# A change to a kernel

A Trainium2 kernel in Tile for eight cores. Each change is traced through the code before it is run; then its result is given, and at the end why.

## The inputs

From the reference program:

~~~python
D_MODEL = 1024
BATCH = 1
SEQ = 1024
DEPTH = 1
ATTN_WIDTH = 512
N_HEADS = 8
HEAD_DIM = 64
N_KV_GROUPS = 2
HEADS_PER_GROUP = N_HEADS // N_KV_GROUPS
KV_WIDTH = N_KV_GROUPS * HEAD_DIM
CMP_LEN = 32
CMP_STRIDE = 16
CMP_HIDDEN = 256
SEL_BLOCK = 64
SEL_TOPN = 16
WINDOW = 512
Q_BLOCK = 64
N_BRANCH = 3
ROPE_THETA = 10000.0
SSM_WIDTH = D_MODEL - ATTN_WIDTH
SSM_GROUP = 16
SSM_GROUPS = SSM_WIDTH // SSM_GROUP
SSM_STATE = 64
SSM_CHUNK = 128
DT_MIN = 1e-3
DT_MAX = 1e-1
EPS = 1e-6
IN_WIDTH = ATTN_WIDTH + 6 * KV_WIDTH + ATTN_WIDTH + N_BRANCH * N_HEADS + 2 * SSM_WIDTH
kernel_name = "hymba_nsa_s5_hybrid"
~~~

The reference program's inputs, by name, type and shape, before any split over the cores:

~~~text
x: bfloat16 [1, 1024, 1024]
c: bfloat16 [1, 1024]
w_ada: bfloat16 [1, 1024, 3072]
b_ada: bfloat16 [1, 3072]
norm_g: bfloat16 [1, 1024]
w_in: bfloat16 [1, 1024, 2840]
q_norm_g: bfloat16 [1, 64]
k_cmp_norm_g: bfloat16 [1, 64]
k_slc_norm_g: bfloat16 [1, 64]
k_win_norm_g: bfloat16 [1, 64]
cmp_pos_k: bfloat16 [1, 32, 64]
cmp_pos_v: bfloat16 [1, 32, 64]
cmp_w1_k: bfloat16 [1, 2048, 256]
cmp_w2_k: bfloat16 [1, 256, 64]
cmp_w1_v: bfloat16 [1, 2048, 256]
cmp_w2_v: bfloat16 [1, 256, 64]
ssm_a_re: bfloat16 [1, 32, 64]
ssm_a_im: bfloat16 [1, 32, 64]
ssm_log_dt: bfloat16 [1, 32]
ssm_b_re: bfloat16 [1, 32, 64, 16]
ssm_b_im: bfloat16 [1, 32, 64, 16]
ssm_c_re: bfloat16 [1, 32, 16, 64]
ssm_c_im: bfloat16 [1, 32, 16, 64]
ssm_d: bfloat16 [1, 512]
glu_w: bfloat16 [1, 512, 512]
glu_b: bfloat16 [1, 512]
w_out: bfloat16 [1, 1024, 1024]
~~~

## The kernel

This version passes the check below. Parts that the changes do not touch are left out, as marked.

~~~python
import math
import ml_dtypes
import numpy as np
import concourse.bass as bass
import concourse.tile as tile
from concourse import mybir
BF = mybir.dt.bfloat16
HF = mybir.dt.float16
F32 = mybir.dt.float32
I32 = mybir.dt.int32
A = mybir.ActivationFunctionType
ALU = mybir.AluOpType
# ... lines 13 to 15 left out
TWO_PI = 6.2831850
# ... lines 17 to 31 left out
def _tables():
# ... lines 33 to 39 left out
    ident = np.eye(128)
# ... lines 41 to 46 left out
def _bc(ap, axis, shape):
    return ap.unsqueeze(axis).to_broadcast(shape)
def kernel(tc, ins, outs):
# ... lines 50 to 52 left out
    ident_t = nc.inline_tensor(ident_np, name="ident_t")
    masks_t = nc.inline_tensor(masks_np, name="masks_t")
    rope_t = nc.inline_tensor(rope_np, name="rope_t")
    pid = nc.sync.partition_id()
    V, G, S_, PE = nc.vector, nc.gpsimd, nc.scalar, nc.tensor
# ... lines 58 to 62 left out
    ):
        def T(shape, dt, name, tag=None):
            return sb.tile(shape, dt, name=name, tag=tag or name)
        def MM(shape, dt, name):
            return pp.tile(shape, dt, name=name, tag="mm", bufs=2)
        def S1(shape, dt, name):
            return pp.tile(shape, dt, name=name, tag="s1", bufs=2)
        def S2(shape, dt, name):
            return pp.tile(shape, dt, name=name, tag="s2", bufs=2)
        def OO(shape, dt, name):
            return pp.tile(shape, dt, name=name, tag="oo", bufs=2)
        modall = T([128, 8, 3], F32, "modall")
        KQ = T([128, 8, 3, 128], HF, "KQ")
# ... lines 76 to 81 left out
        coll = tc.collective(
            replica_groups=[list(range(8))],
            shared_outs=[modall[:], KQ[:], RAW[:], VG[:], UN[:], YR[:], AR[:], OG[:]],
            sems=11,
        )
        with coll as cc, tc.manual_schedule(
            engines={ET.PE, ET.Activation, ET.DVE, ET.Pool, ET.SP}
        ):
            sem = list(cc.sems)
            def a2a(i, dst, src, pat, **kw):
                cc.remote_dma_broadcast_einops(dst, src, remote_sem=sem[i], rearrange=pat, **kw)
                return cc.last_trigger
            ld = nc.sync.dma_start
            def gated(after, **kw):
# ... lines 96 to 121 stand in the diff
            ld(out=rope[:].unsqueeze(1), in_=rope_t[:].rearrange("(n r) f -> n r f", r=8)[:, bass.ds(pid, 1), :])
            g3 = T([128, 3, 64], BF, "g3")
            ld(out=g3[:, 0], in_=ins["q_norm_g"][0:1, :].to_broadcast([128, 64]))
            ld(out=g3[:, 1], in_=ins["k_slc_norm_g"][0:1, :].to_broadcast([128, 64]))
            ld(out=g3[:, 2], in_=ins["k_win_norm_g"][0:1, :].to_broadcast([128, 64]))
            win = ins["w_in"][0].rearrange("(k p) c -> p k c", p=128)
            w_qk = T([128, 8, 1024], BF, "w_qk")
# ... lines 129 to 131 left out
            bre = T([128, 2, 16], BF, "bre")
            bim = T([128, 2, 16], BF, "bim")
            cn = T([16, 2, 4, 64], BF, "cn")
# ... lines 135 to 142 stand in the diff
                ld(out=bre[:], in_=ins["ssm_b_re"][0].rearrange("(q a) p c -> (a p) q c", a=2))
                ld(out=bim[:], in_=ins["ssm_b_im"][0].rearrange("(q a) p c -> (a p) q c", a=2))
                ld(out=cn[:, 0], in_=ins["ssm_c_re"][0].rearrange("g c p -> c g p"))
                ld(out=cn[:, 1], in_=ins["ssm_c_im"][0].rearrange("g c p -> c g p"))
                for k in range(0, 8, 4):
                    ld(out=w_u[:, k:k + 4, :], in_=win[:, k:k + 4, 1792:2328])
                ld(out=w_raw[:], in_=win[:, :, 512:768])
                ld(out=masks[:], in_=masks_t[:])
                for v, nm in enumerate(("k", "v")):
                    ld(out=posn[:, v], in_=ins["cmp_pos_" + nm][0].rearrange("(h l) d -> l h d", h=2))
                for k in range(8):
                    ld(out=dcol[16 * k:16 * k + 16, :], in_=ins["ssm_d"][0].rearrange("(g c) -> c g", c=16))
                ld(out=w_z[:, 0:4, 0:512], in_=win[:, 0:4, 1280:1792])
            one = T([1, 128], BF, "one")
# ... lines 157 to 159 left out
            zrow = T([1, 264], BF, "zrow")
            V.memset(zrow[:], 0.0)
            ones16 = T([128, 128], HF, "ones16")
            V.memset(ones16[:], 1.0)
            mhalf = T([128, 16], F32, "mhalf")
# ... lines 165 to 170 left out
            KR = T([128, 2, 8, 128], HF, "KR")
# ... lines 172 to 181 left out
            def pow_rsqrt(dst, src, scale, eps, P, n, name):
                t = T([P, n], F32, "pw" + name)
                G.tensor_scalar(out=t[:], in0=src, scalar1=scale, scalar2=eps, op0=ALU.mult, op1=ALU.add)
                G.tensor_tensor(out=dst, in0=t[:], in1=mhalf[0:P, 0:n], op=ALU.pow)
            def cmul(dr, di, ar_, ai_, br_, bi_, shape, tag, eng, nbi=None):
# ... lines 187 to 193 left out
                eng.tensor_tensor(out=tc_[:], in0=ar_, in1=bi_ if nbi is None else nbi, op=ALU.mult)
                eng.tensor_tensor(out=td[:], in0=ai_, in1=br_, op=ALU.mult)
                eng.tensor_tensor(out=di, in0=tc_[:], in1=td[:], op=ALU.add if nbi is None else ALU.subtract)
            L = T([128, 2, 2, 16], F32, "L")
# ... lines 198 to 200 left out
            WB = T([128, 2, 2, 128], BF, "WB")
            TT = T([128, 4, 128], BF, "TT")
            sh5 = [128, 2, 8, 16]
# ... lines 204 to 209 stand in the diff
                nr = T([128, 2], F32, "nr")
                G.tensor_scalar(out=nr[:], in0=L[:, 0, :, 6], scalar1=-1.0, scalar2=None, op0=ALU.add)
                ni = L[:, 1, :, 6]
                t1 = T([128, 2], F32, "t1")
                t2 = T([128, 2], F32, "t2")
                den = T([128, 2], F32, "den")
                G.tensor_tensor(out=t1[:], in0=are[:], in1=are[:], op=ALU.mult)
                G.tensor_tensor(out=t2[:], in0=aim[:], in1=aim[:], op=ALU.mult)
# ... lines 218 to 223 stand in the diff
                G.tensor_tensor(out=t2[:], in0=ni, in1=aim[:], op=ALU.mult)
                G.tensor_tensor(out=t1[:], in0=t1[:], in1=t2[:], op=ALU.add)
                G.tensor_tensor(out=fr[:], in0=t1[:], in1=rden[:], op=ALU.mult)
                G.tensor_tensor(out=t1[:], in0=ni, in1=are[:], op=ALU.mult)
                G.tensor_tensor(out=t2[:], in0=nr[:], in1=aim[:], op=ALU.mult)
                G.tensor_tensor(out=t1[:], in0=t1[:], in1=t2[:], op=ALU.subtract)
                G.tensor_tensor(out=fi[:], in0=t1[:], in1=rden[:], op=ALU.mult)
                cmul(bb[:, 0], bb[:, 1], _bc(fr[:], 2, [128, 2, 16]), _bc(fi[:], 2, [128, 2, 16]), bre[:], bim[:],
                     [128, 2, 16], "bbm", G)
            def ssm_ge():
                cmul(GE[:, 0, :, 0:8], GE[:, 1, :, 0:8],
                     _bc(L[:, 0, :, 0:8], 3, sh5), _bc(L[:, 1, :, 0:8], 3, sh5),
                     _bc(bb[:, 0], 2, sh5), _bc(bb[:, 1], 2, sh5), sh5, "ge", V)
            def ssm_zero():
                G.memset(CT[:].rearrange("p i q a c -> p (i q a c)"), 0.0)
                G.memset(CL[:].rearrange("p i q a j c -> p (i q a j c)"), 0.0)
                G.memset(GE[:].rearrange("p a q m c -> p (a q) (m c)")[:, :, 128:240], 0.0)
            def ssm_par2():
                ps_c = MM([128, 4, 16], BF, "ps_c")
                for ri in range(2):
                    for q in range(2):
                        PE.transpose(ps_c[:, 2 * ri + q], cn[:, ri, 2 * q:2 * q + 2].rearrange("c g p -> c (g p)"),
                                     ident[0:16, 0:16])
# ... lines 247 to 253 left out
                for ri in range(2):
                    for q in range(2):
                        PE.transpose(ps_w[:, 2 * ri + q], GE[:, ri, q, 0:8].rearrange("p m c -> p (m c)"), ident[:])
                S_.activation(WB[:].rearrange("p a q f -> p (a q) f"), ps_w[:], A.Copy)
            def ssm_par3():
                ps_t = MM([128, 4, 128], F32, "ps_t")
                for q in range(2):
                    for a in range(2):
                        g = 2 * q + a
                        for j in range(8):
                            for ri in range(2):
                                PE.matmul(ps_t[:, g, 16 * j:16 * j + 16],
# ... lines 266 to 272 stand in the diff
            def ssm_cl():
                f = [T(sh5, F32, f"cl{x}", f"cm{x}") for x in "abcd"]
                Lr, Li = _bc(L[:, 0, :, 8:16], 3, sh5), _bc(L[:, 1, :, 8:16], 3, sh5)
                Cr, Ci = _bc(CC[:, 0], 2, sh5), _bc(CC[:, 1], 2, sh5)
                G.tensor_tensor(out=f[0][:], in0=Lr, in1=Cr, op=ALU.mult)
                G.tensor_tensor(out=f[1][:], in0=Li, in1=Ci, op=ALU.mult)
                G.tensor_tensor(out=f[2][:], in0=Lr, in1=CC2[:].unsqueeze(2).to_broadcast(sh5), op=ALU.mult)
# ... lines 280 to 284 left out
            ch = T([128, 8], F32, "ch")
            V.tensor_scalar(out=ch[:], in0=c8[:], scalar1=0.5, scalar2=None, op0=ALU.mult)
            cth = T([128, 8], F32, "cth")
# ... lines 288 to 293 stand in the diff
            V.tensor_tensor(out=ard[:], in0=are[:], in1=dtt[:], op=ALU.mult)
            mag = T([128, 2, 16], F32, "mag")
            V.tensor_tensor(out=mag[:], in0=_bc(ard[:], 2, [128, 2, 16]), in1=_bc(tau[:], 1, [128, 2, 16]), op=ALU.mult)
            S_.activation(mag[:], mag[:], A.Exp)
            dummy = T([128, 2], F32, "dummy")
            trn = T([128, 2], F32, "trn")
            V.scalar_tensor_tensor(out=trn[:], in0=aim[:], scalar=1.0 / (2.0 * math.pi), in1=dtt[:],
                                   op0=ALU.mult, op1=ALU.mult)
            def frac(dst, src, tmp, eng):
                eng.tensor_scalar(out=tmp, in0=src, scalar1=MAGIC, scalar2=MAGIC, op0=ALU.add, op1=ALU.subtract)
# ... lines 304 to 307 left out
            frac(f1[:], trn[:], tf1[:], V)
            an = T([128, 2, 2, 16], F32, "an")
            V.tensor_tensor(out=an[:, 1], in0=_bc(f1[:], 2, [128, 2, 16]), in1=_bc(tau[:], 1, [128, 2, 16]), op=ALU.mult)
# ... lines 311 to 343 stand in the diff
            ar = T([128, 2, 2, 128], F32, "ar")
            V.tensor_tensor(out=ar[:, 1], in0=_bc(f8[:], 2, [128, 2, 128]), in1=_bc(nn[:], 1, [128, 2, 128]), op=ALU.mult)
# ... lines 346 to 353 stand in the diff
            CG = T([128, 3, 64], F32, "CG")
            G.tensor_tensor(out=CG[:], in0=gf[:], in1=_bc(rope[:, 0:64], 1, [128, 3, 64]), op=ALU.mult)
# ... lines 356 to 362 stand in the diff
            for k in range(8):
                if k % 2:
                    S_.activation(hT[:, k], ps_x[1][:, k // 2], A.Identity, scale=s1[:, k:k + 1], bias=mod[:, k:k + 1])
# ... lines 366 to 374 stand in the diff
            ps_kv = S1([128, 512], F32, "ps_kv")
            for k in range(8):
                PE.matmul(ps_kv[:], hT[:, k], w_qk[:, k, 512:1024], start=(k == 0), stop=(k == 7))
            ps_u = MM([128, 512], F32, "ps_u")
            ps_g = MM([128, 24], F32, "ps_g")
# ... lines 380 to 386 left out
            S_.activation(sq[:].rearrange("p h d -> p (h d)"), ps_q[:], A.Square)
            sk = T([128, 4, 64], F32, "sk", "f1_")
            S_.activation(sk[:].rearrange("p (b h) d -> p b (h d)", b=2), kv4[:, :, 0], A.Square)
            S_.activation(dummy[:, 1:2], mhalf[:, 0:1], A.Exp)
            tq = T([128, 8, 64], F32, "tq", "f2")
            V.tensor_tensor(out=tq[:], in0=q3, in1=_bc(CG[:, 0], 1, [128, 8, 64]), op=ALU.mult)
# ... lines 393 to 395 left out
            pow_rsqrt(hr[:, 0:8], hs[:, 0:8], 1.0, 64e-6, 128, 8, "q")
            uq = T([128, 8, 64], F32, "uq", "f3")
            V.tensor_tensor(out=uq[:, :, 0:32], in0=q3[:, :, 32:64], in1=_bc(SG[:, 0, 0:32], 1, [128, 8, 32]), op=ALU.mult)
# ... lines 399 to 404 stand in the diff
            V.tensor_tensor(out=QB[:, :, 0], in0=q3, in1=_bc(hr[:, 0:8], 2, [128, 8, 64]), op=ALU.mult)
            for b in range(2):
                for g in range(2):
                    S_.activation(VS[:, 4 * g:4 * g + 4, 65 * b:65 * b + 64],
                                  _bc(kv4[:, b, 1, 64 * g:64 * g + 64], 1, [128, 4, 64]), A.Copy)
            gth = T([128, 24], F32, "gth")
            S_.activation(gth[:], ps_g[:], A.Tanh, scale=0.5)
            US = T([128, 8, 64], BF, "US")
            S_.activation(US[:].rearrange("p s f -> p (s f)"), ps_u[:], A.Copy)
# ... lines 414 to 458 left out
            cc.wait_inc(sem[1], 16, acquire=[KQ[:, :, 0]])
            cc.wait_inc(sem[2], 16, acquire=[KQ[64:128, :, 1:3]])
            cc.wait_inc(sem[3], 16, acquire=[UN[:]])
            cc.wait_inc(sem[4], 16, acquire=[VG[:]])
            cc.wait_inc(sem[5], 32, acquire=[RAW[:]])
# ... lines 464 to 469 left out
            for v, nm in enumerate(("k", "v")):
                ld(out=w2[:, v], in_=ins["cmp_w2_" + nm][0].rearrange("(h p) d -> p h d", p=128))
            gkc = T([64, 64], BF, "gkc")
            ld(out=gkc[:], in_=ins["k_cmp_norm_g"][0:1, :].to_broadcast([64, 64]))
            gkq = T([64, 64], F32, "gkq")
            ld(out=w_z[:, :, 512:1024], in_=win[:, :, 2328:2840])
            glub = T([1, 512], BF, "glub")
            ld(out=glub[:], in_=ins["glu_b"][:, :])
            gluw = T([128, 4, 512], BF, "gluw", "wada")
            ld(out=gluw[:], in_=ins["glu_w"][0].rearrange("(k p) c -> p k c", p=128))
            wout = T([128, 8, 1024], BF, "wout", "w_qk")
# ... lines 481 to 510 stand in the diff
                V.tensor_tensor(out=f[2][:], in0=ps_v[:, 1], in1=ROT[:, 0], op=ALU.mult)
                V.tensor_tensor(out=f[3][:], in0=ps_v[:, 0], in1=ROT[:, 1], op=ALU.mult)
                wr = T([128, 2, 128], F32, "wr")
# ... lines 514 to 537 stand in the diff
                        g = 2 * q + a
                        PE.matmul(ps_y[:, g], X[:, g], TT[:, g], start=True, stop=False)
                        for ri in range(2):
                            PE.matmul(ps_y[:, g], SB[:, ri, q], CL[:, ri, q, a].rearrange("p j c -> p (j c)"),
                                      start=False, stop=(ri == 1))
# ... lines 543 to 556 stand in the diff
                                           op0=ALU.add, op1=ALU.mult)
                a2a(6, YR[:], YS[:].rearrange("p j g c -> p j (g c)"), "R p S f -> S p R f")
                cc.wait_inc(sem[6], 16, acquire=[YR[:]])
            cmask, emask, mcmp = masks[:, 0:128], masks[:, 128:256], masks[:, 256:768]
            mx = T([128, 2, 2, 8], F32, "mx")
            HL = T([128, 2, 8, 2], HF, "HL")
            QP = T([64, 8, 128], HF, "QP")
            def relay():
# ... lines 565 to 573 stand in the diff
            def k0_of(b, qt):
                return 0 if b == 0 else max(0, qt - 4)
            def row_max(b, qt, half=0):
# ... lines 577 to 585 left out
                S = S1([128, 512], F32, f"S{b}_{qt}_{half}")
# ... lines 587 to 616 left out
            obank = {}
            def exps(b, q0, i):
                S = S2([128, 512], F32, f"T{b}{q0}_{i}")
# ... lines 620 to 636 left out
                P = rot.tile([128, 512], BF, name=f"P{b}{q0}_{i}", tag="P", bufs=4)
# ... lines 638 to 653 left out
            def combine(o, q0, gate, first, lastg):
                qs = slice(q0, q0 + 4)
                rc = rot.tile([128, 4], F32, name=f"rc{q0}{gate}", tag="rc")
                if gate == 0:
                    V.tensor_scalar(out=rc[:], in0=o[:, :, 64], scalar1=1e-30, scalar2=None, op0=ALU.max)
                    V.reciprocal(rc[:], rc[:])
                else:
                    V.reciprocal(rc[:], o[:, :, 64])
                cf = rot.tile([128, 4], F32, name=f"cf{q0}{gate}", tag="cf")
                V.tensor_tensor(out=cf[:], in0=rc[:], in1=VG[:, qs, 130 + gate], op=ALU.mult)
                dst = acc[:, qs]
                if not first:
                    t = rot.tile([128, 4, 64], F32, name=f"ot{q0}{gate}", tag="ot")
                    dst = t[:]
                V.tensor_tensor(out=dst, in0=o[:, :, 0:64], in1=_bc(cf[:], 2, [128, 4, 64]), op=ALU.mult)
# ... lines 669 to 687 stand in the diff
                V.tensor_tensor(out=hx[:], in0=ps_h[:], in1=hb[:].to_broadcast([128, 4, 64]), op=ALU.add)
                h2 = T([128, 4, 64], F32, "h2")
# ... lines 690 to 703 stand in the diff
                        PE.matmul(ps_kc[:, v], hg[:, 2 * v + h], w2[:, v, h], start=(h == 0), stop=(h == 1))
                vc = T([64, 65], BF, "vc")
                V.memset(vc[:, 64:65], 1.0)
                kq = T([64, 64], F32, "kq")
                kss = T([64, 1], F32, "kss")
# ... lines 709 to 730 stand in the diff
                sc = T([128, 8, 64], F32, "sc", "f2")
# ... lines 732 to 778 stand in the diff
                S_.activation(mT[:, 4:8], ps_mt[:], A.Copy)
            def p1_hi(b):
                return [lambda qt=qt, h=h: row_max(b, qt, h) for qt in (7, 6, 5, 4) for h in range(2)]
            def p1_lo(b):
                return [lambda qt=qt: row_max(b, qt) for qt in (3, 2, 1, 0)]
            def p2(b, q0):
                todo, prev = [], []
                def step(i):
                    new = (b, q0, i, *exps(b, q0, i))
                    if prev:
                        pv(*prev.pop())
                    prev.append(new)
                n = len(PACK[b, q0])
# ... lines 792 to 830 stand in the diff
                cb = slice(512 * b, 512 * b + 512)
                for k in range(4, 8):
# ... lines 833 to 835 left out
            ps_mt = MM([128, 4, 128], BF, "ps_mt0")
            for k in range(4):
                PE.transpose(ps_mt[:, k], MX[:, 128 * k:128 * k + 128], ident[:])
            V.tensor_copy(mT[:, 0:2], ps_mt[:, 0:2])
            S_.activation(mT[:, 2:4], ps_mt[:, 2:4], A.Copy)
            for b in range(2):
# ... lines 842 to 847 left out
                cc.remote_dma_broadcast_einops(OG[:, :, cb], fo[:, cb], remote_sem=sem[8 + b],
                                               repeat="R p f -> S p R f")
            for b in range(2):
                cb = slice(512 * b, 512 * b + 512)
                cc.wait_inc(sem[8 + b], 16, acquire=[OG[:, :, cb]])
# ... lines 853 to 856 left out
~~~

## The check

Each version is built for the chip and then run in the instruction-level simulator with its race detector on. The run must end, and the outputs must be finite and agree with the reference within bounds. A version can fail by a data race, a semaphore race, a deadlock, NaN or inf, wrong values, a read of memory that it has not written, or a refusal by the build. The simulator fills memory that was never written with NaN and refuses most reads of bytes that still belong to an earlier tile. Tile gives a tile its slot at its first write; tiles of one tag take their slots in the order in which the code first writes them, while other ready work may be reordered; a deadlock over slots is found when the kernel is built. The race detector takes semaphore waits and drains, with what follows from them, as order. Queue order serves between TensorE's matmuls and transposes, except in the row-tile case below; on another engine it does not order a compute instruction's write after an earlier compute instruction's read, whatever the distance. It also counts as data races, when nothing orders them, two engines on one PSUM bank and 32-partition quadrant, reads included; two matmuls from different row tiles of one tiling mode into one bank and quadrant; and two Pool instructions in which different Q7 cores both read or both write the same 16 partitions, the cores being counted from each operand's start partition. A wait on an engine's compute instruction covers its earlier compute instructions. Most reads of SBUF or PSUM bytes last written under another tensor's name are refused, padding included.

## Change 1, to the kernel above

~~~diff
--- before.py
+++ after.py
@@ -96,26 +96,25 @@
                 i = ld(**kw)
                 tc.add_manual_dep(i.ins, after.ins.name,
                                   mybir.DependencyInfo(mybir.DependencyClass.Sync, mybir.DependencyReason.DATA))
-            la = nc.scalar.dma_start
             c8 = T([128, 8], BF, "c8")
             ld(out=c8[:], in_=ins["c"][0].rearrange("(p k) -> p k", k=8))
             wada = T([128, 8, 384], BF, "wada")
             for k in range(0, 8, 4):
                 ld(out=wada[:, k:k + 4], in_=ins["w_ada"][0].rearrange("(p k) c -> p k c", k=8)[:, k:k + 4])
+            xo = T([128, 1024], BF, "xo")
+            ld(out=xo[:].unsqueeze(1), in_=ins["x"][0].rearrange("(n r) d -> n r d", r=8)[:, bass.ds(pid, 1), :])
             bada = T([1, 384], BF, "bada")
-            la(out=bada[:], in_=ins["b_ada"][:, :])
+            ld(out=bada[:], in_=ins["b_ada"][:, :])
+            ident = T([128, 128], BF, "ident")
+            ld(out=ident[:], in_=ident_t[:])
             ldt = T([128, 2], BF, "ldt")
             for a in range(2):
-                la(out=ldt[64 * a:64 * a + 64, :],
+                ld(out=ldt[64 * a:64 * a + 64, :],
                    in_=ins["ssm_log_dt"][0].rearrange("(q a) -> a q", a=2)[a:a + 1, :].to_broadcast([64, 2]))
             are = T([128, 2], BF, "are")
-            la(out=are[:], in_=ins["ssm_a_re"][0].rearrange("(q a) p -> (a p) q", a=2))
+            ld(out=are[:], in_=ins["ssm_a_re"][0].rearrange("(q a) p -> (a p) q", a=2))
             aim = T([128, 2], BF, "aim")
-            la(out=aim[:], in_=ins["ssm_a_im"][0].rearrange("(q a) p -> (a p) q", a=2))
-            xo = T([128, 1024], BF, "xo")
-            ld(out=xo[:].unsqueeze(1), in_=ins["x"][0].rearrange("(n r) d -> n r d", r=8)[:, bass.ds(pid, 1), :])
-            ident = T([128, 128], BF, "ident")
-            ld(out=ident[:], in_=ident_t[:])
+            ld(out=aim[:], in_=ins["ssm_a_im"][0].rearrange("(q a) p -> (a p) q", a=2))
             ng = T([128, 8], BF, "ng")
             ld(out=ng[:], in_=ins["norm_g"][0].rearrange("(k p) -> p k", p=128))
             rope = T([128, 128], F32, "rope")
@@ -135,8 +134,9 @@
             dcol = T([128, 4], BF, "dcol")
             posn = T([16, 2, 2, 64], BF, "posn")
             w_z = T([128, 8, 1024], BF, "w_z")
+            ld(out=w_qk[:, 0:2, 0:512], in_=win[:, 0:2, 0:512])
             def loads_mid(after):
-                gated(after, out=w_qk[:, 0:4, 0:512], in_=win[:, 0:4, 0:512])
+                gated(after, out=w_qk[:, 2:4, 0:512], in_=win[:, 2:4, 0:512])
                 ld(out=w_qk[:, 4:8, 0:512], in_=win[:, 4:8, 0:512])
                 for k in range(0, 8, 4):
                     ld(out=w_qk[:, k:k + 4, 512:1024], in_=win[:, k:k + 4, 768:1280])
@@ -204,6 +204,7 @@
             CC = T([128, 2, 2, 16], F32, "CC")
             CC2 = T([128, 2, 16], F32, "CC2")
             bb = T([128, 2, 2, 16], F32, "bb")
+            par = {}
             def ssm_par1():
                 for ri in range(2):
                     G.tensor_tensor(out=L[:, ri], in0=cs16[:, ri], in1=mag[:], op=ALU.mult)
@@ -218,6 +219,9 @@
                 G.tensor_tensor(out=den[:], in0=t1[:], in1=t2[:], op=ALU.add)
                 rden = T([128, 2], F32, "rden")
                 V.reciprocal(rden[:], den[:])
+                par["v"] = (nr, ni, t1, t2, rden)
+            def ssm_par1b():
+                nr, ni, t1, t2, rden = par["v"]
                 fr = T([128, 2], F32, "fr")
                 fi = T([128, 2], F32, "fi")
                 G.tensor_tensor(out=t1[:], in0=nr[:], in1=are[:], op=ALU.mult)
@@ -266,7 +270,7 @@
                                           GE[:, ri, q, 7 - j:15 - j].rearrange("p m c -> p (m c)"),
                                           CT[:, 2 * ri, q, a], start=(ri == 0), stop=(ri == 1))
                 dcf = T([128, 4], F32, "dcf")
-                G.tensor_copy(dcf[:], dcol[:])
+                V.tensor_copy(dcf[:], dcol[:])
                 for g in range(4):
                     V.scalar_tensor_tensor(out=TT[:, g], in0=ident[:], scalar=dcf[:, g:g + 1], in1=ps_t[:, g],
                                            op0=ALU.mult, op1=ALU.add)
@@ -288,6 +292,33 @@
             S_.activation(cth[:], c8[:], A.Tanh, scale=0.5)
             cs = T([128, 8], BF, "cs")
             V.scalar_tensor_tensor(out=cs[:], in0=cth[:], scalar=1.0, in1=ch[:], op0=ALU.add, op1=ALU.mult)
+            V.memset(KR[0:2], -16.0)
+            ps_m = MM([128, 3], F32, "ps_m")
+            PE.matmul(ps_m[:], zrow[:, 0:128], zrow[:, 0:3], start=True, stop=False)
+            for k in range(8):
+                for j in range(3):
+                    PE.matmul(ps_m[:, j:j + 1], wada[:, k, 128 * j:128 * j + 128], cs[:, k:k + 1],
+                              start=False, stop=False)
+            for j in range(3):
+                PE.matmul(ps_m[:, j:j + 1], bada[0:1, 128 * j:128 * j + 128], one[0:1, 0:1], start=False, stop=(j == 2))
+            mod3 = T([128, 3], F32, "mod3")
+            mcopy = V.tensor_copy(mod3[:], ps_m[:])
+            loads_mid(mcopy)
+            cc.remote_dma_broadcast_einops(modall[:], mod3[:], remote_sem=sem[0], repeat="R p f -> S p R f")
+            cc.wait_inc(sem[0], 16, acquire=[modall[:]])
+            mod = modall[:].rearrange("p r j -> p (r j)")
+            id16 = T([128, 128], HF, "id16")
+            V.tensor_copy(id16[:], ident[:])
+            xsq = T([128, 1024], BF, "xsq")
+            ss = T([128, 1], F32, "ss")
+            S_.activation(xsq[:], xo[:], A.Square, accum_out=ss[:])
+            rx = T([128, 1], F32, "rx")
+            pow_rsqrt(rx[:], ss[:], 1.0 / 1024, 1e-6, 128, 1, "x")
+            xn = T([128, 1024], HF, "xn")
+            V.tensor_scalar(out=xn[:], in0=xo[:], scalar1=rx[:], scalar2=None, op0=ALU.mult)
+            ps_x = [S2([128, 4, 128], HF, f"ps_x{i}") for i in range(2)]
+            for k in range(8):
+                PE.transpose(ps_x[k % 2][:, k // 2], xn[:, 128 * k:128 * k + 128], id16[:])
             dtt = T([128, 2], F32, "dtt")
             S_.activation(dtt[:], ldt[:], A.Exp)
             ard = T([128, 2], F32, "ard")
@@ -311,33 +342,6 @@
             V.tensor_scalar(out=an[:, 0], in0=an[:, 1], scalar1=0.25, scalar2=None, op0=ALU.add)
             tan = T([128, 2, 2, 16], F32, "tan")
             frac(an[:], an[:], tan[:], V)
-            ps_m = MM([128, 3], F32, "ps_m")
-            PE.matmul(ps_m[:], zrow[:, 0:128], zrow[:, 0:3], start=True, stop=False)
-            for j in range(3):
-                PE.matmul(ps_m[:, j:j + 1], bada[0:1, 128 * j:128 * j + 128], one[0:1, 0:1], start=False, stop=False)
-            for k in range(8):
-                for j in range(3):
-                    PE.matmul(ps_m[:, j:j + 1], wada[:, k, 128 * j:128 * j + 128], cs[:, k:k + 1],
-                              start=False, stop=(k == 7 and j == 2))
-            mod3 = T([128, 3], F32, "mod3")
-            mcopy = V.tensor_copy(mod3[:], ps_m[:])
-            loads_mid(mcopy)
-            cc.remote_dma_broadcast_einops(modall[:], mod3[:], remote_sem=sem[0], repeat="R p f -> S p R f")
-            cc.wait_inc(sem[0], 16, acquire=[modall[:]])
-            mod = modall[:].rearrange("p r j -> p (r j)")
-            id16 = T([128, 128], HF, "id16")
-            V.tensor_copy(id16[:], ident[:])
-            xsq = T([128, 1024], BF, "xsq")
-            ss = T([128, 1], F32, "ss")
-            S_.activation(dummy[:, 0:1], mhalf[:, 0:1], A.Sin)
-            S_.activation(xsq[:], xo[:], A.Square, accum_out=ss[:])
-            rx = T([128, 1], F32, "rx")
-            pow_rsqrt(rx[:], ss[:], 1.0 / 1024, 1e-6, 128, 1, "x")
-            xn = T([128, 1024], HF, "xn")
-            V.tensor_scalar(out=xn[:], in0=xo[:], scalar1=rx[:], scalar2=None, op0=ALU.mult)
-            ps_x = [S2([128, 4, 128], HF, f"ps_x{i}") for i in range(2)]
-            for k in range(8):
-                PE.transpose(ps_x[k % 2][:, k // 2], xn[:, 128 * k:128 * k + 128], id16[:])
             f8 = T([128, 2], F32, "f8")
             V.tensor_scalar(out=f8[:], in0=f1[:], scalar1=8.0, scalar2=None, op0=ALU.mult)
             frac(f8[:], f8[:], tf1[:], V)
@@ -346,8 +350,6 @@
             V.tensor_scalar(out=ar[:, 0], in0=ar[:, 1], scalar1=0.25, scalar2=None, op0=ALU.add)
             tar = T([128, 2, 2, 128], F32, "tar", "f5")
             frac(ar[:], ar[:], tar[:], V)
-            cs16 = T([128, 2, 2, 16], F32, "cs16")
-            S_.activation(cs16[:], an[:], A.Sin, scale=TWO_PI)
             gf = T([128, 3, 64], F32, "gf")
             G.tensor_copy(gf[:, 0], g3[:, 0])
             G.tensor_scalar(out=gf[:, 1:3], in0=g3[:, 1:3], scalar1=8.0, scalar2=None, op0=ALU.mult)
@@ -356,7 +358,6 @@
             SG = T([128, 3, 64], F32, "SG")
             G.tensor_tensor(out=SG[:, :, 0:32], in0=gf[:, :, 32:64], in1=_bc(rope[:, 64:96], 1, [128, 3, 32]), op=ALU.mult)
             G.tensor_tensor(out=SG[:, :, 32:64], in0=gf[:, :, 0:32], in1=_bc(rope[:, 96:128], 1, [128, 3, 32]), op=ALU.mult)
-            ssm_par1()
             s1 = T([128, 8], F32, "s1")
             V.scalar_tensor_tensor(out=s1[:], in0=mod[:, 8:16], scalar=1.0, in1=ng[:], op0=ALU.add, op1=ALU.mult)
             hT = T([128, 8, 128], HF, "hT")
@@ -366,9 +367,11 @@
                 else:
                     V.tensor_scalar(out=hT[:, k], in0=ps_x[0][:, k // 2], scalar1=s1[:, k:k + 1],
                                     scalar2=mod[:, k:k + 1], op0=ALU.mult, op1=ALU.add)
+            cs16 = T([128, 2, 2, 16], F32, "cs16")
+            S_.activation(cs16[:], an[:], A.Sin, scale=TWO_PI)
             ROT = T([128, 2, 2, 128], F32, "ROT")
             S_.activation(ROT[:], ar[:], A.Sin, scale=TWO_PI)
-            V.memset(KR[0:2], -16.0)
+            ssm_par1()
             ps_q = S1([128, 512], F32, "ps_q")
             for k in (0, 2, 1, 4, 3, 6, 5, 7):
                 PE.matmul(ps_q[:], hT[:, k], w_qk[:, k, 0:512], start=(k == 0), stop=(k == 7))
@@ -399,6 +402,7 @@
             V.tensor_tensor(out=uq[:, :, 32:64], in0=q3[:, :, 0:32], in1=_bc(SG[:, 0, 32:64], 1, [128, 8, 32]), op=ALU.mult)
             V.reduce_sum(hs[:, 8:12], sk[:], axis=AX.X)
             pow_rsqrt(hr[:, 8:12], hs[:, 8:12], 1.0, 64e-6, 128, 4, "k")
+            ssm_par1b()
             V.tensor_tensor(out=tq[:], in0=tq[:], in1=uq[:], op=ALU.add)
             QB = T([128, 8, 2, 64], HF, "QB")
             V.tensor_tensor(out=QB[:, :, 1], in0=tq[:], in1=_bc(hr[:, 0:8], 2, [128, 8, 64]), op=ALU.mult)
@@ -481,30 +485,36 @@
             for k in (4, 0):
                 ld(out=wout[:, k:k + 4], in_=ins["w_out"][0].rearrange("(k p) c -> p k c", p=128)[:, k:k + 4])
             zg = T([128, 1024], BF, "zg")
-            def z_half(b):
+            def z_chain(b):
                 cb = slice(512 * b, 512 * b + 512)
                 ps_z = MM([128, 512], F32, f"ps_z{b}")
                 for k in range(8):
                     PE.matmul(ps_z[:], hT[:, k], w_z[:, k, cb], start=(k == 0), stop=(k == 7))
+                    if k % 2:
+                        yield
                 zt = T([128, 512], F32, f"zt{b}", "f2")
                 S_.activation(zt[:], ps_z[:], A.Tanh, scale=0.5)
+                yield
                 V.scalar_tensor_tensor(out=zg[:, cb], in0=zt[:], scalar=1.0, in1=ps_z[:], op0=ALU.add, op1=ALU.mult)
             X = T([128, 4, 128], BF, "X")
             SB = T([128, 2, 2, 128], BF, "SB")
             YS = T([128, 8, 4, 16], BF, "YS")
-            def ssm_in():
+            def ssm_chain():
                 UG = T([128, 4, 8, 16], BF, "UG")
                 V.tensor_copy(UG[:], UN[:].rearrange("p r (g c) -> p g r c", c=16))
                 ps_X = MM([128, 4, 128], BF, "ps_X")
                 for g in range(4):
                     PE.transpose(ps_X[:, g], UG[:, g].rearrange("p r c -> p (r c)"), ident[:])
                 S_.activation(X[:], ps_X[:], A.Copy)
+                yield
+                yield
                 ps_v = MM([128, 2, 2, 128], F32, "ps_v")
                 for ri in range(2):
                     for q in range(2):
                         for a in range(2):
                             PE.matmul(ps_v[64 * a:64 * a + 64, ri, q], WB[:, ri, q, 64 * a:64 * a + 64],
                                       X[:, 2 * q + a], start=True, stop=True)
+                yield
                 f = [T([128, 2, 128], F32, f"v{i}") for i in range(4)]
                 V.tensor_tensor(out=f[0][:], in0=ps_v[:, 0], in1=ROT[:, 0], op=ALU.mult)
                 V.tensor_tensor(out=f[1][:], in0=ps_v[:, 1], in1=ROT[:, 1], op=ALU.mult)
@@ -514,24 +524,26 @@
                 wi = T([128, 2, 128], F32, "wi")
                 G.tensor_tensor(out=wr[:], in0=f[0][:], in1=f[1][:], op=ALU.add)
                 G.tensor_tensor(out=wi[:], in0=f[2][:], in1=f[3][:], op=ALU.subtract)
-                return wr, wi
-            def ssm_scan(wr, wi):
+                yield
+                ssm_par3()
+                yield
                 zr = T([128, 2, 128], F32, "zr")
                 zi = T([128, 2, 128], F32, "zi")
-                for q in range(2):
-                    rho = mag[:, q, 15:16].to_broadcast([128, 128])
-                    V.tensor_tensor_scan(out=zr[:, q], data0=rho, data1=wr[:, q], initial=0.0, op0=ALU.mult, op1=ALU.add)
-                    V.tensor_tensor_scan(out=zi[:, q], data0=rho, data1=wi[:, q], initial=0.0, op0=ALU.mult, op1=ALU.add)
-                G.memset(SB[:, :, :, 0:1], 0.0)
-                za, zb, zc, zd = (T([128, 2, 128], F32, f"z{i}", f"v{i}") for i in range(4))
-                G.tensor_tensor(out=za[:], in0=zr[:], in1=ROT[:, 0], op=ALU.mult)
+                for z, w in ((zr, wr), (zi, wi)):
+                    for q in range(2):
+                        rho = mag[:, q, 15:16].to_broadcast([128, 128])
+                        V.tensor_tensor_scan(out=z[:, q], data0=rho, data1=w[:, q], initial=0.0,
+                                             op0=ALU.mult, op1=ALU.add)
+                    if z is zr:
+                        za, zb, zc, zd = (T([128, 2, 128], F32, f"z{i}", f"v{i}") for i in range(4))
+                        G.tensor_tensor(out=za[:], in0=zr[:], in1=ROT[:, 0], op=ALU.mult)
+                        G.tensor_tensor(out=zc[:], in0=zr[:], in1=ROT[:, 1], op=ALU.mult)
                 V.tensor_tensor(out=zb[:], in0=zi[:], in1=ROT[:, 1], op=ALU.mult)
-                G.tensor_tensor(out=zc[:], in0=zr[:], in1=ROT[:, 1], op=ALU.mult)
                 V.tensor_tensor(out=zd[:], in0=zi[:], in1=ROT[:, 0], op=ALU.mult)
                 G.tensor_tensor(out=SB[:, 0, :, 1:128], in0=za[:, :, 0:127], in1=zb[:, :, 0:127], op=ALU.subtract)
                 G.tensor_tensor(out=SB[:, 1, :, 1:128], in0=zc[:, :, 0:127], in1=zd[:, :, 0:127], op=ALU.add)
-            yst = {}
-            def ssm_y1():
+                for _ in range(4):
+                    yield
                 ps_y = MM([128, 4, 128], F32, "ps_y")
                 for q in range(2):
                     for a in range(2):
@@ -543,14 +555,14 @@
                 yf = T([128, 512], F32, "yf", "f0")
                 S_.activation(yf[:], ps_y[:].rearrange("p g f -> p (g f)"), A.Copy)
                 y2 = T([128, 512], F32, "y2", "f3")
-                G.tensor_tensor(out=y2[:], in0=yf[:], in1=yf[:], op=ALU.mult)
+                S_.activation(y2[:], ps_y[:].rearrange("p g f -> p (g f)"), A.Square)
                 G.tensor_scalar(out=y2[:], in0=y2[:], scalar1=GELU_B, scalar2=1.0, op0=ALU.mult, op1=ALU.add)
                 G.tensor_tensor(out=y2[:], in0=y2[:], in1=yf[:], op=ALU.mult)
-                yst["yf"], yst["y2"] = yf, y2
-            def ssm_y2():
-                yf, y2 = yst["yf"], yst["y2"]
+                for _ in range(5):
+                    yield
                 yt = T([128, 512], F32, "yt", "f4")
                 S_.activation(yt[:], y2[:], A.Tanh, scale=GELU_A)
+                yield
                 for g in range(4):
                     V.scalar_tensor_tensor(out=YS[:, :, g], in0=yt[:, 128 * g:128 * g + 128].rearrange("p (j c) -> p j c", c=16),
                                            scalar=1.0, in1=yf[:, 128 * g:128 * g + 128].rearrange("p (j c) -> p j c", c=16),
@@ -565,9 +577,8 @@
                 for b in (1, 0):
                     V.tensor_copy(QX[b][64:128].rearrange("p q (r n) -> p q r n", n=16),
                                   KQ[64:128, :, 0].rearrange("p r (q n) -> p q r n", n=16))
-                for b in (1, 0):
-                    S_.activation(KR[64:128, b].rearrange("p e (r n) -> p e r n", n=16),
-                                  KQ[64:128, :, 1 + b].rearrange("p r (e n) -> p e r n", n=16), A.Copy)
+                    V.tensor_copy(KR[64:128, b].rearrange("p e (r n) -> p e r n", n=16),
+                                  KQ[64:128, :, 1 + b].rearrange("p r (e n) -> p e r n", n=16))
             def relay_p():
                 G.tensor_copy(QP[:].rearrange("p q (r n) -> p q r n", n=16),
                               KQ[0:64, :, 0].rearrange("p r (q n) -> p q r n", n=16))
@@ -669,19 +680,21 @@
                 if not first:
                     V.tensor_tensor(out=AS[:, qs] if lastg else acc[:, qs], in0=acc[:, qs], in1=dst, op=ALU.add)
             cst = {}
-            def cmp_hidden():
+            def cmp_chain():
                 ps_p = MM([128, 2, 16], BF, "ps_p")
                 for v in range(2):
                     for h in range(2):
                         PE.transpose(ps_p[64 * h:64 * h + 64, v], posn[:, v, h], ident[0:16, 0:16])
                 for v in range(2):
                     V.tensor_copy(RAW[:, v, :, 126:128], ps_p[:, v].rearrange("p (a r) -> p r a", a=2))
+                yield
                 ps_h = MM([128, 4, 64], F32, "ps_h")
                 for v in range(2):
                     for h in range(2):
                         for l in range(16):
                             PE.matmul(ps_h[:, 2 * v + h], w1[:, v, l, 128 * h:128 * h + 128],
                                       RAW[:, v, l % 8, l // 8:128:2], start=(l == 0), stop=(l == 15))
+                        yield
                 hb = T([128, 4, 1], F32, "hb")
                 V.tensor_copy(hb[:], ps_h[:, :, 63:64])
                 hx = T([128, 4, 64], F32, "hx")
@@ -690,14 +703,15 @@
                 G.tensor_tensor(out=h2[:], in0=hx[:], in1=hx[:], op=ALU.mult)
                 G.tensor_scalar(out=h2[:], in0=h2[:], scalar1=GELU_B, scalar2=1.0, op0=ALU.mult, op1=ALU.add)
                 G.tensor_tensor(out=h2[:], in0=h2[:], in1=hx[:], op=ALU.mult)
-                cst["hx"], cst["h2"] = hx, h2
-            def cmp_out():
-                hx, h2 = cst["hx"], cst["h2"]
                 G.tensor_tensor(out=gkq[:], in0=gkc[:], in1=g3[0:64, 0], op=ALU.mult)
+                for _ in range(4):
+                    yield
                 ht = T([128, 4, 64], F32, "ht")
                 S_.activation(ht[:], h2[:], A.Tanh, scale=GELU_A)
+                yield
                 hg = T([128, 4, 64], HF, "hg")
                 V.scalar_tensor_tensor(out=hg[:], in0=ht[:], scalar=1.0, in1=hx[:], op0=ALU.add, op1=ALU.mult)
+                yield
                 ps_kc = MM([64, 2, 64], F32, "ps_kc")
                 for v in range(2):
                     for h in range(2):
@@ -709,22 +723,25 @@
                 S_.activation(kq[:], ps_kc[:, 0], A.Square, scale=0.5, accum_out=kss[:])
                 krs = T([64, 1], F32, "krs")
                 pow_rsqrt(krs[:], kss[:], 1.0 / 64, 1e-6, 64, 1, "c")
+                yield
                 V.tensor_scalar(out=vc[:, 0:64], in0=ps_kc[:, 1], scalar1=0.5, scalar2=None, op0=ALU.mult)
+                yield
+                yield
                 kcn = T([64, 64], F32, "kcn")
                 V.tensor_scalar(out=kcn[:], in0=ps_kc[:, 0], scalar1=krs[:], scalar2=0.5, op0=ALU.mult, op1=ALU.mult)
                 kcb = T([64, 64], HF, "kcb")
                 V.tensor_tensor(out=kcb[:], in0=kcn[:], in1=gkq[:], op=ALU.mult)
+                yield
                 ps_ct = MM([64, 64], HF, "ps_ct")
                 PE.transpose(ps_ct[:], kcb[:], id16[0:64, 0:64])
                 kcT = T([64, 64], HF, "kcT")
                 V.tensor_copy(kcT[:], ps_ct[:])
-                cst["vc"], cst["kcT"] = vc, kcT
-            def cmp_soft():
-                kcT = cst["kcT"]
+                yield
                 ps_s = MM([128, 8, 64], F32, "ps_s")
                 PE.matmul(ps_s[:].rearrange("p q n -> p (q n)"), ident[:], mcmp, start=True, stop=False)
                 for qt in range(8):
                     PE.matmul(ps_s[:, qt], QP[:, qt], kcT[:], start=False, stop=(qt == 7))
+                yield
                 nmc = T([128, 8], F32, "nmc")
                 V.tensor_reduce(out=nmc[:], in_=ps_s[:], axis=AX.X, op=ALU.max, negate=True)
                 V.tensor_scalar(out=nmc[:], in0=nmc[:], scalar1=1.0e29, scalar2=None, op0=ALU.min)
@@ -732,47 +749,54 @@
                 V.tensor_tensor(out=sc[:], in0=ps_s[:], in1=_bc(nmc[:], 2, [128, 8, 64]), op=ALU.add)
                 pc = T([128, 8, 64], BF, "pc")
                 S_.activation(pc[:], sc[:], A.Exp)
+                yield
+                yield
                 ps_pt = MM([64, 8, 128], BF, "ps_pt")
                 for qt in range(8):
                     PE.transpose(ps_pt[:, qt], pc[:, qt], ident[:])
                 pct = T([64, 8, 128], BF, "pct")
                 S_.activation(pct[:], ps_pt[:], A.Copy)
-                cst["pct"] = pct
-            def cmp_pv(q0):
-                pct, vc = cst["pct"], cst["vc"]
-                o = MM([128, 4, 65], F32, f"oc{q0}")
-                for i in range(4):
-                    PE.matmul(o[:, i], pct[:, q0 + i], vc[:], start=True, stop=True)
-                combine(o, q0, 0, False, False)
+                yield
+                yield
+                for q0 in (4, 0):
+                    o = MM([128, 4, 65], F32, f"oc{q0}")
+                    for i in range(4):
+                        PE.matmul(o[:, i], pct[:, q0 + i], vc[:], start=True, stop=True)
+                    combine(o, q0, 0, False, False)
+                    yield
             gb = T([128, 1024], F32, "gb", "SRC")
             def gate_rows():
                 for b in range(2):
-                    ps_gb = MM([128, 4, 128], F32, f"ps_gb{b}")
-                    for k in range(4):
-                        dg = rot.tile([128, 128], HF, name=f"dg{b}{k}", tag="dg")
-                        G.tensor_scalar(out=dg[:], in0=id16[:], scalar1=mod[:, 16 + 4 * b + k:17 + 4 * b + k],
-                                        scalar2=None, op0=ALU.mult)
-                        PE.matmul(ps_gb[:, k], ones16[:], dg[:], start=True, stop=True)
-                    S_.activation(gb[:, 512 * b:512 * b + 512], ps_gb[:].rearrange("p k f -> p (k f)"), A.Copy)
+                    dg = T([128, 4, 128], HF, f"dg{b}", f"f{b}_")
+                    G.tensor_tensor(out=dg[:], in0=_bc(id16[:], 1, [128, 4, 128]),
+                                    in1=_bc(mod[:, 16 + 4 * b:20 + 4 * b], 2, [128, 4, 128]), op=ALU.mult)
+                    ps_gb = MM([128, 512], F32, f"ps_gb{b}")
+                    PE.matmul(ps_gb[:], ones16[:], dg[:].rearrange("p k f -> p (k f)"), start=True, stop=True)
+                    S_.activation(gb[:, 512 * b:512 * b + 512], ps_gb[:], A.Copy)
             MX = T([128, 1024], BF, "MX", "xsq")
             mT = T([128, 8, 128], BF, "mT")
-            def glu():
+            def glu_chain():
                 y_own = YR[:].rearrange("p r f -> p (r f)")
                 ps_yt = MM([128, 4, 128], BF, "ps_yt")
                 for k in range(4):
                     PE.transpose(ps_yt[:, k], y_own[:, 128 * k:128 * k + 128], ident[:])
                 yT = T([128, 4, 128], BF, "yT")
                 S_.activation(yT[:], ps_yt[:], A.Copy)
+                yield
+                yield
                 ps_gl = MM([128, 512], F32, "ps_gl")
                 for k in range(4):
                     PE.matmul(ps_gl[:], yT[:, k], gluw[:, k], start=(k == 0), stop=False)
                 PE.matmul(ps_gl[:], two[:], glub[:], start=False, stop=True)
                 sg = T([128, 512], F32, "sg", "f3")
                 S_.activation(sg[:], ps_gl[:], A.Tanh, scale=0.25)
+                yield
+                yield
                 sy = T([128, 512], F32, "sy", "f4")
                 V.scalar_tensor_tensor(out=sy[:], in0=sg[:], scalar=1.0, in1=y_own, op0=ALU.add, op1=ALU.mult)
                 V.scalar_tensor_tensor(out=MX[:, 512:1024], in0=sy[:], scalar=0.125, in1=zg[:, 512:1024],
                                        op0=ALU.mult, op1=ALU.mult)
+                yield
                 ps_mt = MM([128, 4, 128], BF, "ps_mt1")
                 for k in range(4):
                     PE.transpose(ps_mt[:, k], MX[:, 512 + 128 * k:640 + 128 * k], ident[:])
@@ -792,39 +816,43 @@
                 todo = [lambda i=i: step(i) for i in range(n)]
                 todo.append(lambda: pv(*prev.pop()))
                 return todo
-            def weave(*lists):
+            def weave(side, rate, *lists):
                 items = sorted(((i + 0.5) / len(l), j, i) for j, l in enumerate(lists) for i in range(len(l)))
                 for _, j, i in items:
                     lists[j][i]()
+                    for _ in range(rate):
+                        next(side, None)
+            def side_work():
+                yield from ssm_chain()
+                yield from z_chain(0)
+                yield from cmp_chain()
+                yield from z_chain(1)
+                yield from glu_chain()
+            side = side_work()
             ssm_zero()
             ssm_ge()
+            gate_rows()
             ssm_par2()
             ssm_cl()
             relay()
-            weave(p1_lo(1))
-            ssm_par3()
+            relay_p()
+            weave(side, 1, p1_lo(1))
             rows(1, 0)
-            wr_wi = ssm_in()
-            weave(p1_hi(0), p2(1, 0), [lambda: None, lambda: ssm_scan(*wr_wi)])
+            weave(side, 1, p1_hi(0), p2(1, 0))
             rows(0, 4)
             combine(obank[1, 0], 0, 2, True, False)
-            ssm_y1()
-            relay_p()
-            weave(p1_hi(1) + p1_lo(0), p2(0, 4), [lambda: None, ssm_y2, cmp_hidden])
+            weave(side, 1, p1_hi(1), p2(0, 4))
             rows(1, 4)
+            combine(obank[0, 4], 4, 1, True, False)
+            weave(side, 2, p1_lo(0), p2(1, 4))
             rows(0, 0)
-            combine(obank[0, 4], 4, 1, True, False)
-            weave(p2(1, 4), [cmp_out, lambda: z_half(0)])
-            weave(p2(0, 0), [cmp_soft])
-            gate_rows()
-            cmp_pv(0)
-            cmp_pv(4)
+            weave(side, 2, p2(0, 0))
+            for _ in side:
+                pass
             combine(obank[1, 4], 4, 2, False, True)
             combine(obank[0, 0], 0, 1, False, True)
-            z_half(1)
             a2a(7, AR[:], AS[:], "R (S n) q d -> S (q n) R d", sizes={"n": 16})
             cc.wait_inc(sem[7], 16, acquire=[AR[:]])
-            glu()
             ps_o = [S1([128, 512], F32, f"ps_o{b}") for b in range(2)]
             fo = T([128, 1024], BF, "fo", "xn")
             for b in range(2):
~~~

### Trace

1. Inventory of the hunks.
- Loads: `la` goes and all loads use `ld`; `xo` and `ident` move up; `w_qk[:, 0:2, 0:512]` becomes an ungated load, and the gated one covers 2:4.
- `ssm_par1` splits, with `par["v"]` carrying tiles to `ssm_par1b`; the `dcf` copy moves from Pool to Vector.
- The `ps_m`, `mod3`, `modall`, `ps_x` block and `V.memset(KR[0:2])` move up; `bada` becomes the last matmul; the dummy Sin goes; `cs16` and `ssm_par1()` move after `hT`.
- `z_half`, `ssm_in/scan/y1/y2`, `cmp_*` and `glu` become generators. In the scan part the z loop is reordered, and the line `G.memset(SB[:, :, :, 0:1], 0.0)` is deleted. `y2` comes from a Square on ScalarE.
- `relay` copies KR on Vector; `gate_rows` uses one `dg` per half, tags `f0_`/`f1_`, and is called early.
- `weave` takes `side` and a rate; the tail calls are reordered.

2. Loads. `w_qk` rows 0:2, 2:4 and 4:8 for columns 0:512 cover all eight k; columns 512:1024 are still loaded in the loop. `ldt`, `are`, `aim` and `bada` keep the same destinations and shapes. The gate uses `mcopy`, which is defined before `loads_mid(mcopy)`. Complete.

3. `ps_m`. The zero matmul with `start=True` writes all three columns. Twenty-four wada matmuls and three bada matmuls then accumulate, and `stop=(j == 2)` ends it. `one`, `zrow` and `cs` are written earlier. The Trainium skill says `first_mm` clears the bits over the bank and later matmuls add where the bit is set; only one `first_mm` appears here, so the sum is intact.

4. Does the removed Sin leave `dummy` unwritten where read? It is only an output, at `S_.activation(dummy[:, 1:2], mhalf[:, 0:1], A.Exp)`. No reader is printed.

5. Names. `cs16` is assigned before `ssm_par1()`, which now follows `ROT`. `ssm_par1` stores `nr, ni, t1, t2, rden`; `ssm_par1b()` runs after the k-norm and fills `bb`; `ssm_ge()` reads `bb` later, in the tail. `mag` and `an` are written above. Every name is bound before its use.

6. `gate_rows`. `id16` broadcast on axis 1 and `mod[:, 16 + 4 * b:20 + 4 * b]` on axis 2 give [128,4,128] each; for b=1 the slice is 20:24 of 24. Both are in SBUF, so Pool may read them. `dg` is 1024 bytes per partition, equal to `sk` in tag `f1_`. One matmul of N=512 fp32 fills one bank. `gb` takes tag `SRC`, whose other holder is in left-out lines, so its last reader is not judged here.

7. Engine legality. `S_.activation(y2[:], ps_y..., A.Square)` reads PSUM on ScalarE, which is allowed, and both the Copy and the Square are on the same engine. The `dcf` copy on Vector and the KR copies on Vector read SBUF. No Pool instruction gains a PSUM operand.

8. MM slots (2 buffers). The chain holds one at a time: `ps_X` is read before `ps_v`; `ps_v` is fully read by f[0..3] before `ssm_par3` opens `ps_t`; `ps_kc` is read by `kcn` before `ps_ct` is written. `ps_z` stays open over yields, which leaves one slot for whatever the left-out row code takes. No printed line needs a third.

9. Tags v0..v3. `za`..`zd` reuse the slots of f[0..3], whose last readers are the `wr`/`wi` Pool ops, issued earlier in code order. `zr`'s two Pool products precede the `zi` scans; nothing waits backwards. Tag f2 goes zt0, `sc`, zt1, strictly one after another in the side generator; f3 and f4 go `y2`/`yt`, then `sg`/`sy`. No cycle.

10. Could `combine(o, 4, 0, False, False)` read `acc` before its first write? Side yields before it: ssm 15 (2+1+1+1+4+5+1), z 5, cmp 21. So `oc4` needs the 42nd `next`. The weaves up to `rows(1, 4)` give 4 + 8 + 8 plus the lengths of `p2(1, 0)` and `p2(0, 4)`, which rest on the unprinted `PACK`. With about 4 and 8 items that is 32, and `combine(obank[0, 4], 4, 1, True, False)` follows at once. For q0=0, the `True` combine comes even earlier. This looks ordered, though `PACK` is unseen.

11. Collectives. `a2a(6, ...)` sits in `ssm_chain`; `glu_chain` reads YR after the wait on sem[6]. `for _ in side: pass` exhausts the side before `a2a(7, ...)`. Semaphore indices 0 to 9 keep one use each in the printed waits.

12. Who writes `SB`? Allocated by `SB = T([128, 2, 2, 128], BF, "SB")`. In the new chain the only writes are `out=SB[:, 0, :, 1:128]` and `out=SB[:, 1, :, 1:128]`: columns 1 to 127 of each (ri, q). Column 0, the initial state before the first chunk, was written by the deleted memset.

13. Does another line fill column 0? `ssm_zero` clears CT, CL and GE columns 128:240 only. The span from the `SB` allocation to its reader is printed in full, as is the side chain, and no added hunk touches SB. The remaining left-out stretches are unchanged, outside this span, and belong to other functions.

14. The reader: `PE.matmul(ps_y[:, g], SB[:, ri, q], CL[...])` takes all 128 columns of `SB[:, ri, q]` as the stationary operand. For g=0, ri=0, column 0 is 128 partitions of unwritten bytes; the same holds for every (ri, q). Column 0 becomes output row 0 of `ps_y`, so NaN would spread to `yf`, YS and the output if the read were let through.

15. Weighing. The unwritten column is read on every schedule, in the second weave. The possible trouble over the `SRC` tag or `PACK` rests on unseen lines. The build sees no illegal operand on the printed lines. The forecast is failure by a read of never-written memory at the `ps_y` matmul; NaN further on is the same fault seen later.

Verdict before the run: it reads memory that it has not written, or goes out of bounds (chance of passing: 4 in 100).

### Result

The version read memory that it had not written, or went out of bounds.

~~~text
concourse.bass_interp.WorkerFailure: Worker process crashed during simulation: 2 (exit code 1), 3 (exit code 1), 4 (exit code 1), 5 (exit code 1), 7 (exit code 1), 8 (exit code 1)
Worker 2 raised RuntimeError: Attempt to read data for sbuf tensor SB_517 (id: 122) accessed memory that's partially uninitialized
(The other workers' errors are in this exception's `raised`, and on stderr.)
~~~

## Trying a fix

Steps 12 to 14 hold this fault. Worker 2's tensor SB_517 (id: 122) is `SB`, "partially uninitialized" because both writes cover only `1:128`, while the `ps_y` matmul reads column 0 of each `SB[:, ri, q]`. The deleted memset of `0:1` must return before that read.

~~~diff
--- before.py
+++ after.py
@@ -530,4 +530,5 @@
                 zr = T([128, 2, 128], F32, "zr")
                 zi = T([128, 2, 128], F32, "zi")
+                G.memset(SB[:, :, :, 0:1], 0.0)
                 for z, w in ((zr, wr), (zi, wi)):
                     for q in range(2):
~~~

The memset fills the four missing columns with the zero initial state, and the two product writes fill columns 1 to 127, so every column that the `ps_y` matmul reads is written. It takes one Pool instruction and no new space. The build already got as far as simulation, so a slot deadlock is unlikely. A race or a wrong value later in the interleaved side chain, hidden by the early stop, remains the main risk. Chance of passing: 87 in 100.

The patched version passed the check.

The run confirms that column 0 of `SB` was the gap and that the rest of the change passes with it filled; the patched version was not run on a chip. The patch cures the fault and gives up only the deletion of the memset. `ssm_zero`, called before the first weave, would be another place. The forecast's fear of a hidden race or wrong value did not come true in the simulator.

## Why change 1 failed

The deciding rule, that most reads of memory never written are refused, this matmul's among them, comes from the check. Before the change, the memset in `ssm_scan`, called before `ssm_y1`, protected the `ps_y` matmul.

A chip (not run) would be harmed: by the code, whatever the bytes held would enter row 0 of `ps_y` as initial state, right only if they happened to be zero.

The trace in hindsight. Steps 12 to 14 decided it; 12 and 14 hold. Step 13's "belong to other functions" is too broad: among others, lines 414 to 458, 464 to 469 and the left-out lines from 833 on stand in the kernel's own body; those named here run before `SB` is allocated or after its reader, and the printed message bears out its conclusion. The yield counts recount: 15 for the ssm chain, 5 for `z_chain`, 21 for `cmp_chain` up to the first `combine`, so the 42nd `next` is right. The `ps_y` matmuls follow nine yields, so they run on the tenth `next`; the first weave supplies four, which puts them in the second if `p2(1, 0)` and `p1_hi(0)` give at least six items, and `p1_hi(0)` alone gives eight.

Step 10 guessed the lengths of `PACK`, step 6 left tag `SRC` open, and step 8 left open the slots of unprinted row code. In step 11, "one use each" fits the printed waits only by their number: the sends on `sem[1]` to `sem[5]` are unprinted, and the wait on `sem[5]` is for 32 where the others are for 16. The patched version keeps those lines and passes, so in the simulator they were no fault.

To carry over. When a stage is rewritten as a generator and its statements are reordered, list each removed write and check that the writes left behind still cover everything that a later instruction reads.
